# A change to a kernel

A Trainium2 kernel in raw Bass. Each change is traced through the code before it is run; then its result is given, and at the end why.

## The inputs

From the reference program:

~~~python
D_MODEL = 1024
BATCH = 1
SEQ = 256
DEPTH = 2
CHUNK = 64
N_A_LAYERS = DEPTH // 2
N_B_LAYERS = DEPTH - N_A_LAYERS
HEAD_DIM = 64
MIX_WIDTH = D_MODEL
MEM_HEADS = 4
MEM_WIDTH = MEM_HEADS * HEAD_DIM
MIXER_WIDTH = MIX_WIDTH - MEM_WIDTH
POOL_WINDOWS = (2, 4, 8, 16)
POOL_GROUPS = len(POOL_WINDOWS)
POOL_GROUP_WIDTH = MIXER_WIDTH // POOL_GROUPS
ATTN_HEADS = MIXER_WIDTH // HEAD_DIM
KV_HEADS = 4
GQA_GROUP = ATTN_HEADS // KV_HEADS
WINDOW = 128
WINDOW_CHUNKS = WINDOW // CHUNK
ROT_DIM = HEAD_DIM // 4
ROPE_THETA = 500000.0
D_FF = ((8 * D_MODEL // 3 + 127) // 128) * 128
N_MEM = 256
EPS = 1e-6
NEG_INF = -1e30
kernel_name = 'hybrid_pool_swa_sink_yoco_encoder'
_drawn_inputs = setup_inputs
def setup_inputs(seed: int = 0) -> dict:
    key = jax.random.key(seed)
    ks = jax.random.split(key, 26)
    def nrm(k, shape, fan_in):
        return jax.random.normal(k, shape, jnp.float32) * (fan_in ** -0.5)
    def gain(k, shape):
        return 1.0 + 0.05 * jax.random.normal(k, shape, jnp.float32)
    start = jax.random.randint(ks[2], (BATCH, 1), 0, 4096, dtype=jnp.int32) * CHUNK
    positions = (start + jnp.arange(SEQ, dtype=jnp.int32)[None, :]).astype(jnp.int32)
    return {
        'x': jax.random.normal(ks[0], (BATCH, SEQ, D_MODEL), jnp.float32),
        'mem': jax.random.normal(ks[1], (BATCH, N_MEM, D_MODEL), jnp.float32),
        'positions': positions,
        'ffn1_norm': gain(ks[3], (DEPTH, D_MODEL)),
        'ffn1_w_gate_up': nrm(ks[4], (DEPTH, D_MODEL, 2 * D_FF), D_MODEL),
        'ffn1_w_down': nrm(ks[5], (DEPTH, D_FF, D_MODEL), D_FF),
        'mix_norm': gain(ks[6], (DEPTH, D_MODEL)),
        'w_in': nrm(ks[7], (DEPTH, D_MODEL, MIX_WIDTH), D_MODEL),
        'w_out': nrm(ks[8], (DEPTH, MIX_WIDTH, D_MODEL), MIX_WIDTH),
        'pool_w': nrm(ks[9], (N_A_LAYERS, POOL_GROUPS, POOL_GROUP_WIDTH, POOL_GROUP_WIDTH), POOL_GROUP_WIDTH),
        'pool_scale': gain(ks[10], (N_A_LAYERS, MIXER_WIDTH)),
        'attn_q_norm': gain(ks[11], (N_B_LAYERS, HEAD_DIM)),
        'attn_sinks': 0.5 * jax.random.normal(ks[12], (N_B_LAYERS, ATTN_HEADS), jnp.float32),
        'kv_norm': gain(ks[13], (D_MODEL,)),
        'w_kv': nrm(ks[14], (D_MODEL, 2 * KV_HEADS * HEAD_DIM), D_MODEL),
        'k_norm': gain(ks[15], (HEAD_DIM,)),
        'mem_norm': gain(ks[16], (DEPTH, D_MODEL)),
        'w_mem_kv': nrm(ks[17], (DEPTH, D_MODEL, 2 * MEM_WIDTH), D_MODEL),
        'mem_q_norm': gain(ks[18], (DEPTH, HEAD_DIM)),
        'mem_k_norm': gain(ks[19], (DEPTH, HEAD_DIM)),
        'ffn2_norm': gain(ks[20], (DEPTH, D_MODEL)),
        'ffn2_w_gate_up': nrm(ks[21], (DEPTH, D_MODEL, 2 * D_FF), D_MODEL),
        'ffn2_w_down': nrm(ks[22], (DEPTH, D_FF, D_MODEL), D_FF),
    }
def setup_inputs(seed=0):
    import zlib
    import numpy as np
    out = dict(_drawn_inputs(seed))
    spreads = {}
    factors = {'attn_q_norm': 8.0,
     'attn_sinks': 8.0,
     'kv_norm': 7.912,
     'k_norm': 8.0,
     'mem_norm': 8.0,
     'mem_q_norm': 8.0,
     'mem_k_norm': 8.0}
    for name, (base, spread) in spreads.items():
        noise = np.random.default_rng([zlib.crc32(name.encode()), seed]).standard_normal(out[name].shape)
        drawn = base * np.exp(spread * noise) if base else spread * noise
        out[name] = __import__('jax').numpy.asarray(drawn.astype(out[name].dtype))
    for name, factor in factors.items():
        out[name] = (out[name] * factor).astype(out[name].dtype)
    return out
~~~

## The kernel

This version passes the check below. Parts that the changes do not touch are left out, as marked.

~~~python
from contextlib import ExitStack
import numpy as np
import concourse.bass as bass
from concourse import mybir
F32 = mybir.dt.float32
F32R = mybir.dt.float32r
I32 = mybir.dt.int32
ALU = mybir.AluOpType
ACT = mybir.ActivationFunctionType
AX = mybir.AxisListType
P = 128
D = 1024
S = 256
NT = S // P
KC = D // P
# ... lines 16 to 19 left out
MIXER = 768
# ... lines 21 to 28 left out
CHUNK = 64
ROT = HD // 4
RH = ROT // 2
EPS = 1e-6
# ... lines 33 to 39 stand in the diff
TR_BANK = 6
FIRST_BANKS = ((SUM_BANK, SUM_BANK + 1), (SUM_BANK + 2, SUM_BANK + 3))
RS_BANK = SUM_BANK + 1
KV_BANK = GU_BANK + 2
def two_pi_parts():
    a = np.floor(2 * np.pi * 2 ** 9) / 2 ** 9
    b = np.floor((2 * np.pi - a) * 2 ** 22) / 2 ** 22
    return float(a), float(b), float(2 * np.pi - a - b)
STAGES = [("ffn0", 0), ("mkv0", 2), ("z0b", 2), ("z0a", 2), ("out0", 4), ("ffn1", 0), ("kv", 2),
# ... lines 49 to 86 left out
SPLIT_GAIN = {"H0": 0, "H45": 1, "H2": 4, "H7": 5, "H3": 6, "H8": 7, "K45": 8}
SUMS = ["H0", "M", "H2", "H3", "H45", "H7", "H8"]
TURNS = ["H0", "M", "H2", "Y0", "H3", "H45", "H7", "Y1", "H8"]
SCALES = ["H0", "H2", "H3", "K45", "H45", "H7", "H8"]
SPLITS = ["H0", "M", "H2", "Y0", "H3", "K45", "H45", "H7", "Y1", "H8"]
SPLIT_INTO = {"M": "side", "Y0": "y", "Y1": "y", "K45": "y"}
STEP_OF = {"H0": 0, "H2": 1, "H3": 2, "H45": 3, "H7": 4, "H8": 5}
# ... lines 94 to 96 left out
HEADTS = [("mq0", 7, 1), ("mk0", 6, 0), ("k1", 6, 2), ("mk1", 1, 3)]
# ... lines 98 to 105 left out
ROUND_BANK = (6, 4, 4, 6, 4, 6, 4, 6)
# ... lines 107 to 110 left out
def shape_constants():
    ident = np.eye(P, dtype=np.float32)
# ... lines 113 to 130 left out
def encoder_kernel(nc, a, out):
    with ExitStack() as ctx:
        def sb(name, shape, dt=F32):
            return ctx.enter_context(nc.sbuf_tensor(name, shape, dt))
        def sem(name):
            return ctx.enter_context(nc.semaphore(name))
        ps = ctx.enter_context(nc.psum_tensor("ps", [P, 8, 512], F32))
# ... lines 138 to 144 left out
        both = sb("mainT", [P, KC, 2, S], F32R)
        tr_hi = {n: sb(f"{n}T_hi", [P, KC, S], F32R) for n in ("side", "y")}
        tr_lo = {n: sb(f"{n}T_lo", [P, KC, S], F32R) for n in ("side", "y")}
        tr_hi["main"], tr_lo["main"] = both[:, :, 0, :], both[:, :, 1, :]
        zp_hi, zp_lo = (x["y"][:, :, :].rearrange("p k t -> p (k t)")[:, 0:NT * MIXER].rearrange("p (t d) -> p t d", t=NT)
                        for x in (tr_hi, tr_lo))
        gate_up_f = sb("gate_up_f", [P, 2, 2, S])
# ... lines 152 to 160 left out
        kT = sb("kT", [P, KVH, S])
        mkT = sb("mkT", [P, MEMH // 2, S])
        mqT = sb("mqT", [P, MEMH // 2, S])
# ... lines 164 to 168 left out
        qT = shared[:, 0:8 * S].rearrange("p (n t) -> p n t", n=8)
        probs = sb("probs", [P, 2, SOFT])
        pT = sb("pT", [P, 2, SOFT])
        gain_rows = [pT[0:FIRST_GAINS * KC, 0, 0:P], pT[0:(GAINS - FIRST_GAINS) * KC, 0, P:2 * P]]
        squares = probs[:, 1, :]
        rs_rows = pT[:, 1, 0:S]
        pooledT = [kv_sb[0:GC, :, :].rearrange("p t n -> p (t n)").rearrange("p (c t) -> p c t", c=8),
                   kT[0:GC, :, :].rearrange("p h t -> p (h t)").rearrange("p (c t) -> p c t", c=8)]
        ident = sb("ident", [P, P])
# ... lines 178 to 195 left out
        row_max = sb("row_max", [P, 2, 8])
        neg_max = sb("neg_max", [P, 2, 8])
        sink_p = sb("sink_p", [P, 2, 8])
        den = sb("den", [P, 2, 8])
# ... lines 200 to 206 stand in the diff
        gains_landed = [sem(f"gains_landed{g}") for g in range(2)]
# ... lines 208 to 218 stand in the diff
        hi_ready = [sem(f"hi_ready{s}") for s in range(SLOTS)]
        lo_ready = [sem(f"lo_ready{s}") for s in range(SLOTS)]
        weights_used = [sem(f"weights_used{s}") for s in range(SLOTS)]
        row_summed = sem("row_summed")
        row_scaled = sem("row_scaled")
        turned = [[sem(f"turned{t}{b}") for b in range(2)] for t in range(NT)]
        scaled = [[sem(f"scaled{t}{b}") for b in range(2)] for t in range(NT)]
        split_hi = [[sem(f"split_hi{t}{b}") for b in range(2)] for t in range(NT)]
        split_lo = [[sem(f"split_lo{t}{b}") for b in range(2)] for t in range(NT)]
# ... lines 228 to 288 left out
        def sum_of(eng, r, t, b):
# ... lines 290 to 295 left out
            elif t == 0:
# ... lines 297 to 300 left out
            return w[:, 2 * b:2 * b + 2, :]
        def split_no(name):
            return SPLITS.index(name) + 1
        def turn_no(name):
# ... lines 305 to 312 stand in the diff
        def first_gain(k):
            g = SPLIT_GAIN["H0"] * KC + k
            return gain_col[:, g:g + 1]
        def scaled_view(t, b):
            return z[:, t, b * 512:(b + 1) * 512].rearrange("p (k t) -> p k t", k=4)
        def row_scale(name, t):
# ... lines 319 to 331 left out
        def turn_bank(name, t, b):
            return TURN_BANK.get((name, t, b), SUM_BANK + 2 * t + b)
# ... lines 334 to 338 left out
        def score_view(r):
            kind, t, h0, nh, width = ROUNDS[r]
            bank = ROUND_BANK[r]
            return ps[:, bank:bank + 2, 0:nh // 2 * width].rearrange("p w (q k) -> p w q k", k=width)
# ... lines 343 to 362 left out
        def z_bank(l, t, n):
            return (SUM_BANK + t + 2 * (1 - n)) if l == 0 else (GU_BANK if n == 0 else SUM_BANK + 2) + t
        x_dram = a["x"][0].rearrange("(t p) d -> p t d", p=P)
        block = ctx.enter_context(nc.Block())
        @block.sync
        def _(sp):
# ... lines 369 to 375 left out
            def load(unit, b, parts, turn=0):
                s, c = unit
                if not isinstance(turn, int) or c + turn > 0:
                    sp.wait_ge(lo_ready[s], (c + turn) * 2 + (b - 1))
                for dst, src in parts:
                    sp.dma_start(dst, src).then_inc(raw_landed[s][b], 16)
# ... lines 382 to 395 left out
            def load_dense(name, m):
                w = dense[name].rearrange("(k p) n -> p k n", p=P)
                n, j = unit_part(name, m)
                for b in range(2):
                    load(UNIT[name, m], b, [(w_raw[UNIT[name, m][0]][:, kk, :],
                                             w[:, 4 * j + kk, n * 512:(n + 1) * 512]) for kk in (2 * b, 2 * b + 1)])
# ... lines 402 to 406 left out
                    load_dense(name, 1)
            def load_first(k):
                sp.dma_start(w_raw[FIRST_UNIT[k // 4][0]][:, k % 4, :].rearrange("p (j f) -> p j f", j=2),
# ... lines 410 to 425 stand in the diff
            load_first(3)
            for k in range(4, KC):
                load_first(k)
            for name, n in STAGES:
                if n == 0:
                    load_gate_up(name, 1, (1, 0) if name == "ffn0" else (0, 1))
                    if name == "ffn0":
                        sp.dma_start(ycat[:, :, :], a["mem"][0].rearrange("(t p) d -> p t d", p=P)).then_inc(mem_landed, 16)
                    load_down(name, 0)
                    with sp.Fori(2, STEPS) as i:
# ... lines 436 to 445 left out
            for t, b in ((0, 0), (0, 1), (1, 0)):
                sp.wait_ge(h_ready[t][b], 6)
                sp.dma_start(out_dram[:, t, b * 512:(b + 1) * 512],
                             h[:, t, b * 512:(b + 1) * 512]).then_inc(out_landed, 16)
            for e in range(2):
                sp.wait_ge(h_ready[1][1], 6 + e)
                cols = slice(512 + e * 256, 512 + (e + 1) * 256)
                sp.dma_start(out_dram[:, 1, cols], h[:, 1, cols]).then_inc(out_landed, 16)
            sp.wait_ge(out_landed, 16 * (2 * NT + 1))
        @block.gpsimd
        def _(pool):
            step = [0]
            def link(ins):
                step[0] += 1
                ins.then_inc(pool_step, 1)
                pool.wait_ge(pool_step, step[0])
            def row_roots(name):
                for t in range(NT):
                    c = SUMS.index(name) * NT + t
                    pool.wait_ge(row_summed, c + 1)
                    link(nc.gpsimd.tensor_scalar(row_ms[:, c:c + 1], row_ss[:, c:c + 1], 1.0 / D, EPS, ALU.mult, ALU.add))
                    nc.gpsimd.tensor_tensor(row_rs[:, c:c + 1], row_ms[:, c:c + 1], minus_half[:, 0:1],
                                            ALU.pow).then_inc(row_scaled, 1)
            def head_roots(entry):
                name, t = (entry, None) if isinstance(entry, str) else entry
                x = HEADNORMS.index(name)
                cols = slice(0, 8) if t is None else slice(8 * t, 8 * t + 8)
                pool.wait_ge(head_summed, head_no(entry))
                share, eps = (1.0, EPS * HD) if "q" in name else (1.0 / HD, EPS)
                link(nc.gpsimd.tensor_scalar(head_ms[:, x, cols], head_ss[:, x, cols], share, eps, ALU.mult, ALU.add))
# ... lines 476 to 511 left out
            for name, first, n in GAIN_ROWS[1:]:
                src = a[name].rearrange("l (k p) -> (l k) p", p=P) if n == 2 else a[name].rearrange("(k p) -> k p", p=P)
                row = (first - FIRST_GAINS) * KC
                pool.dma_start(gain_rows[1][row:row + n * KC, :], src).then_inc(gains_landed[1], 16)
            row_roots("H0")
# ... lines 517 to 539 left out
        def _(act):
            def high(stage, unit, j, halves=(0, 1), turn=0):
                s, c = unit
                landings = 32 if s == UNIT["ffn0", 1][0] else 0
                for b in halves:
# ... lines 545 to 547 left out
                    if stage not in WEIGHT_GAIN:
                        ins = nc.scalar.copy(half(w_hi[s], b), half(w_raw[s], b))
                    else:
                        for kk in (2 * b, 2 * b + 1):
                            g = WEIGHT_GAIN[stage] * KC + 4 * j + kk
                            ins = nc.scalar.activation(w_hi[s][:, kk, :], w_raw[s][:, kk, :], ACT.Copy,
                                                       scale=gain_col[:, g:g + 1])
                    ins.then_inc(hi_ready[s], 1)
            def high_first(k):
                s, _ = FIRST_UNIT[k // 4]
                act.wait_ge(first_landed[k], 16)
                nc.scalar.copy(w_hi[s][:, k % 4, :], w_raw[s][:, k % 4, :]).then_inc(hi_ready[s] if k % 2 else first_hi, 1)
            def high_unit(name, m, halves=(0, 1)):
                high(name, UNIT[name, m], unit_part(name, m)[1], halves)
            def row_sum(name, t):
                src = ycat if name == "M" else h
                c = SUMS.index(name) * NT + t
# ... lines 565 to 573 stand in the diff
                if c > 0:
                    act.wait_ge(row_summed, c)
                nc.scalar.activation(squares, src[:, t, :], ACT.Square,
                                     accum_out=row_ss[:, c:c + 1]).then_inc(row_summed, 1)
            def split(name, t, b):
                if name in SCALES:
                    act.wait_ge(scaled[t][b], scale_no(name, t, b))
                    src = scaled_view(t, b)
                else:
                    act.wait_ge(turned[t][b], turn_no(name))
                    src = turned_view(name, t, b)
                nc.scalar.copy(tr_hi[SPLIT_INTO.get(name, "main")][:, 4 * b:4 * b + 4, t * P:(t + 1) * P],
                               src).then_inc(split_hi[t][b], 1)
            def parts(f, c, fb):
                if fb == 0:
                    act.wait_ge(gu_done, f * STEPS + c + 1)
                elif isinstance(c, int) and (f, c) == (0, 0):
# ... lines 591 to 596 left out
                nc.scalar.copy(gate_up_f[:, :, fb, :],
                               ps[:, GU_BANK + 2 * fb:GU_BANK + 2 * fb + 2, S:2 * S]).then_inc(parts_copied, 1)
# ... lines 599 to 601 left out
            def scale_rows(f):
                act.wait_ge(rs_turned, f + 1)
                nc.scalar.copy(rs_rows, ps[:, RS_BANK, 0:S]).then_inc(rs_ready, 1)
            def actT_high(f, c):
                s, used = UNIT[f"ffn{f}", "down"]
                act.wait_ge(act_ready, (f * STEPS + c) * 2 + 2)
                if not isinstance(c, int) or c > 0:
# ... lines 609 to 628 stand in the diff
                e0 = f * STEPS
                def first_step():
                    if f == 0:
                        parts(f, 0, 0)
# ... lines 633 to 635 left out
                        nc.scalar.copy(gain_col[:, FIRST_GAINS * KC:GAINS * KC],
                                       ps[:, RS_BANK, S:S + (GAINS - FIRST_GAINS) * KC]).then_inc(gains_ready, 1)
# ... lines 638 to 695 left out
            def head_copy(y):
                name, bank, g = HEADTS[y]
# ... lines 698 to 705 left out
                nc.scalar.activation(dst[:, :, :].rearrange("p n t -> p (n t)"), src, ACT.Copy,
                                     scale=head_gain_col[:, g:g + 1]).then_inc(headT_ready, 1)
            def query_copy(n, t):
# ... lines 709 to 712 left out
                if n == 0:
                    ins = nc.scalar.activation(dst, src, ACT.Copy, scale=head_gain_col[:, 4:5])
                else:
                    nc.scalar.activation(dst[:, 0:2, :], src[:, 0:2, :], ACT.Copy, scale=head_gain_col[:, 4:5])
                    ins = nc.scalar.activation(dst[:, 2:4, :], src[:, 2:4, :], ACT.Copy, scale=head_gain_col[:, 5:6])
                ins.then_inc(qT_ready, 1)
            def z_copy(l, n, t):
# ... lines 720 to 724 left out
                scale, src, cols = row_scale(norm, t), ps[:, z_bank(l, t, n), :], slice(n * 512, (n + 1) * 512)
                if l == 0 and n == 0:
                    ins = nc.scalar.activation(zp_hi[:, t, cols], src, ACT.Copy, scale=scale)
                elif l == 0:
                    nc.scalar.activation(z[:, t, MIXER:D], src[:, MIXER - 512:512], ACT.Copy, scale=scale)
                    ins = nc.scalar.activation(zp_hi[:, t, 512:MIXER], src[:, 0:MIXER - 512], ACT.Copy, scale=scale)
                else:
                    ins = nc.scalar.activation(z[:, t, cols], src, ACT.Copy, scale=scale)
                ins.then_inc(z_ready, 1)
# ... lines 734 to 742 left out
            def exponentials(r):
# ... lines 744 to 750 left out
                for n, w, q, head in slots(r):
                    ins = nc.scalar.activation(probs_view(r)[:, n, :], score_view(r)[:, w, q, :], ACT.Exp,
                                               bias=neg_max[:, r % 2, n:n + 1], scale=scale_view(r)[:, head:head + 1],
                                               accum_out=den[:, r % 2, n:n + 1])
                    if q == nh // 2 - 1:
                        ins.then_inc(probs_ready, 1)
            act.dma_start(ident[:, :], a["c_ident"]).then_inc(ident_landed, 16)
            act.dma_start(gain_rows[0], a["ffn1_norm"].rearrange("l (k p) -> (l k) p", p=P)).then_inc(gains_landed[0], 16)
            act.wait_ge(ones_ready, 1)
            nc.scalar.activation(table_scratch[:, :], table_scratch[:, :], ACT.Silu)
# ... lines 761 to 775 stand in the diff
            row_sum("H0", 0)
            high("ffn0", UNIT["ffn0", 1], 1, (0,), turn=1)
            row_sum("H0", 1)
            def sines():
# ... lines 780 to 801 left out
            ffn(0, "H0", "H2")
# ... lines 803 to 816 left out
            for i, c in enumerate(POOL_PAIRS):
                act.wait_ge(pooled_done, i + 1)
                pair = ps[0:GC, SUM_BANK + i, :].rearrange("p (c t n) -> p c t n", c=2, t=NT)
                for t in range(NT):
                    nc.scalar.copy(pooledT[t][:, 2 * c:2 * c + 2, :], pair[:, :, t, :]).then_inc(pooled_ready, 1)
# ... lines 822 to 836 left out
            for t in range(NT):
                product_done(act, t, kv_done, 1, UNIT["kv", 1])
                act.wait_ge(row_scaled, row_scaled_no("H45", t))
                nc.scalar.activation(kv_sb[:, t, :], ps[:, KV_BANK + t, :], ACT.Copy,
                                     scale=row_scale("H45", t)).then_inc(kv_ready, 1)
# ... lines 842 to 880 left out
        def _(dve):
            step_count = [0]
            def link(ins):
                step_count[0] += 1
                ins.then_inc(dve_step, 1)
                dve.wait_ge(dve_step, step_count[0])
            def low(stage, unit, j, halves=(0, 1), turn=0):
                s, c = unit
                for b in halves:
                    dve.wait_ge(hi_ready[s], (c + turn) * 2 + (b + 1))
                    if stage not in WEIGHT_GAIN:
                        ins = nc.vector.tensor_tensor(half(w_lo[s], b), half(w_raw[s], b), half(w_hi[s], b).bitcast(F32),
                                                      ALU.subtract)
                    else:
                        for kk in (2 * b, 2 * b + 1):
                            g = WEIGHT_GAIN[stage] * KC + 4 * j + kk
                            ins = nc.vector.scalar_tensor_tensor(
                                out=w_lo[s][:, kk, :], in0=w_raw[s][:, kk, :], scalar=gain_col[:, g:g + 1],
                                in1=w_hi[s][:, kk, :].bitcast(F32), op0=ALU.mult, op1=ALU.subtract)
                    ins.then_inc(lo_ready[s], 1)
            def low_first(k):
                s, _ = FIRST_UNIT[k // 4]
                if k % 2:
                    dve.wait_ge(hi_ready[s], k % 4 // 2 + 1)
                else:
                    dve.wait_ge(first_hi, k // 2 + 1)
                nc.vector.tensor_tensor(w_lo[s][:, k % 4, :], w_raw[s][:, k % 4, :], w_hi[s][:, k % 4, :].bitcast(F32),
                                        ALU.subtract).then_inc(lo_ready[s] if k % 2 else first_lo, 1)
            def low_unit(name, m, halves=(0, 1)):
                low(name, UNIT[name, m], unit_part(name, m)[1], halves)
            def scale(name, t, b):
                g = SPLIT_GAIN[name] * KC + 4 * b
                dve.wait_ge(turned[t][b], turn_no(name))
                if name == "H45":
                    dve.wait_ge(split_lo[t][b], split_no("K45"))
                    dve.wait_ge(split_hi[t][b], split_no("K45"))
                nc.vector.tensor_tensor(scaled_view(t, b), turned_view(name, t, b),
                                        gain_col[:, g:g + 4].unsqueeze(2).to_broadcast([P, 4, P]),
                                        ALU.mult).then_inc(scaled[t][b], 1)
            def split(name, t, b):
                dest = SPLIT_INTO.get(name, "main")
                hi = tr_hi[dest][:, 4 * b:4 * b + 4, t * P:(t + 1) * P]
                lo = tr_lo[dest][:, 4 * b:4 * b + 4, t * P:(t + 1) * P]
# ... lines 924 to 957 stand in the diff
            def adds(f, c, fb):
                bank = GU_BANK + 2 * fb
                n = (f * STEPS + c) * 2 + (fb + 1)
                dve.wait_ge(parts_copied, n)
                nc.vector.tensor_tensor(silu_g[:, fb, :], ps[:, bank, 0:S], silu_g[:, fb, :],
                                        ALU.add).then_inc(gate_summed, 1)
                nc.vector.tensor_tensor(act_f[:, fb, :], ps[:, bank + 1, 0:S], act_f[:, fb, :],
                                        ALU.add).then_inc(up_summed, 1)
            def gate_scale(f, c, fb):
# ... lines 967 to 969 left out
                nc.vector.tensor_tensor(silu_g[:, fb, :], silu_g[:, fb, :], rs_rows, ALU.mult).then_inc(gate_ready, 1)
# ... lines 971 to 973 left out
            def gated(f, c, fb):
                dve.wait_ge(silu_ready, (f * STEPS + c) * 2 + (fb + 1))
                nc.vector.scalar_tensor_tensor(out=act_f[:, fb, :], in0=act_f[:, fb, :], scalar=0.5,
                                               in1=silu_g[:, fb, :], op0=ALU.mult, op1=ALU.mult).then_inc(act_ready, 1)
            def act_low(dst, e):
                dve.wait_ge(actT_hi_ready, e + 1)
                hi = actT_hi if dst is actT_lo else endT_hi
                nc.vector.tensor_tensor(dst[:, :, :, :].rearrange("p c t n -> p (c t n)"),
                                        act_f[:, :, :].rearrange("p c n -> p (c n)"),
                                        hi[:, :, :, :].rearrange("p c t n -> p (c t n)").bitcast(F32),
                                        ALU.subtract).then_inc(actT_lo_ready, 1)
            def residual(r, norm, t, b):
# ... lines 986 to 991 left out
                nc.vector.scalar_tensor_tensor(out=part, in0=ps[:, SUM_BANK + 2 * t + b, :], scalar=weight, in1=part,
                                               op0=ALU.mult, op1=ALU.add).then_inc(h_ready[t][b], 1)
            def ffn(f, norm, after, behind=None):
# ... lines 995 to 1047 left out
                if after is None:
                    residual(r, norm, 0, 0)
                    part = h[:, 1, 512:1024]
                    nc.vector.scalar_tensor_tensor(out=part, in0=ps[:, SUM_BANK + 3, :], scalar=row_scale(norm, 1),
                                                   in1=part, op0=ALU.mult, op1=ALU.add).then_inc(last_added, 1)
# ... lines 1053 to 1055 left out
                    for e in range(2):
                        dve.wait_ge(last_done, e + 1)
                        part = h[:, 1, 512 + e * 256:512 + (e + 1) * 256]
                        nc.vector.scalar_tensor_tensor(out=part, in0=ps[:, GU_BANK + e, 0:256],
                                                       scalar=row_scale(norm, 1), in1=part,
                                                       op0=ALU.mult, op1=ALU.add).then_inc(h_ready[1][1], 1)
# ... lines 1062 to 1077 left out
            def kv_copy(dst, done, ready, base, name, norm, bank, t):
                product_done(dve, t, done, base // NT + 1, UNIT[name, 1])
                dve.wait_ge(row_scaled, row_scaled_no(norm, t))
                nc.vector.tensor_scalar(dst[:, t, :], ps[:, bank + t, :], row_scale(norm, t), None,
                                        ALU.mult).then_inc(ready, 1)
# ... lines 1083 to 1107 left out
            def query_turn(n, t):
# ... lines 1109 to 1112 left out
                turn_pairs(v, 8, slice(t, t + 1), rot["q"]).then_inc(q_ready, 1)
# ... lines 1114 to 1119 left out
            def gained_tables():
                dve.wait_ge(rope_ready, 1)
                for first, i in ((0, 0), (8, 1)):
                    for place, (table, half_no) in enumerate(((6, 0), (7, 1), (6, 1), (7, 0))):
                        g = rot_gain[:, i, half_no * RH:(half_no + 1) * RH].unsqueeze(1).to_broadcast([P, NT, RH])
                        ins = nc.vector.tensor_tensor(rope[:, first + place, :, :], rope[:, table, :, :], g, ALU.mult)
# ... lines 1126 to 1150 left out
            def maxima(r):
# ... lines 1152 to 1161 left out
                if kind == "band":
# ... lines 1163 to 1166 left out
                    nc.vector.tensor_scalar(neg, mx, -1.0, None, ALU.mult).then_inc(max_ready, 1)
                else:
                    nc.vector.scalar_tensor_tensor(out=slot_order(neg), in0=slot_order(mx), scalar=-1.0, in1=scale_of,
                                                   op0=ALU.mult, op1=ALU.mult).then_inc(max_ready, 1)
# ... lines 1171 to 1184 left out
            def output(r):
# ... lines 1186 to 1188 left out
                nc.vector.tensor_tensor(
                    ycat[:, t, base:base + nh * HD].rearrange("p (q w d) -> p q w d", w=2, d=HD),
                    ps[:, ROUND_BANK[r], 0:nh * HD].rearrange("p (q w d) -> p q w d", w=2, d=HD),
                    den[:, r % 2, 0:nh].rearrange("p (w q) -> p q w", w=2).unsqueeze(3).to_broadcast([P, nh // 2, 2, HD]),
                    ALU.mult).then_inc(o_ready, 1)
            def pool_split_out(name, after):
# ... lines 1195 to 1198 left out
                scale(after, 0, 0)
# ... lines 1200 to 1202 left out
                scale(after, 1, 0)
                residual(r, None, 0, 1)
                split(after, 1, 0)
                scale(after, 0, 1)
# ... lines 1207 to 1210 left out
            def attention_split_out(name, after):
# ... lines 1212 to 1220 left out
                scale(after, 1, 0)
                scale(after, 0, 1)
                split(after, 1, 0)
                split(after, 0, 1)
                residual(r, None, 1, 1)
                low_unit(name, 1, (0,))
# ... lines 1227 to 1246 stand in the diff
            low_first(7)
            ffn(0, "H0", "H2")
            def pool_output(t):
                for g in range(GROUPS):
                    dve.wait_ge(pool_y_done, t + 1)
                    nc.vector.scalar_tensor_tensor(
                        out=ycat[:, t, g * GW:(g + 1) * GW],
                        in0=ps[:, SUM_BANK + 2 * t + g // 2, (g % 2) * GW:(g % 2 + 1) * GW],
                        scalar=inv_count[:, t, g:g + 1], in1=pool_scale[:, g * GW:(g + 1) * GW],
                        op0=ALU.mult, op1=ALU.mult).then_inc(pool_y_ready, 1)
            def pool_low(n, t):
                cols = slice(0, 512) if n == 0 else slice(512, MIXER)
                dve.wait_ge(row_scaled, row_scaled_no("H2", t))
                dve.wait_ge(z_ready, Z_ORDER.index((0, n)) * NT + t + 1)
                nc.vector.scalar_tensor_tensor(out=zp_lo[:, t, cols], in0=ps[:, z_bank(0, t, n), 0:cols.stop - cols.start],
                                               scalar=row_scale("H2", t), in1=zp_hi[:, t, cols].bitcast(F32),
                                               op0=ALU.mult, op1=ALU.subtract).then_inc(pool_lo_ready, 1)
# ... lines 1264 to 1309 left out
            def keys():
# ... lines 1311 to 1317 left out
                for t in range(NT):
                    ins = nc.vector.tensor_copy(twice_keys[:, t, :, :, :],
                                                head_view("k1")[:, t, :, :].unsqueeze(2).to_broadcast([P, KVH, 2, HD]))
                ins.then_inc(head_ready, 1)
# ... lines 1322 to 1329 left out
            mkv1 = (mkv_sb, mkv_done, mkv_ready, NT, "mkv1", "M", SUM_BANK)
# ... lines 1331 to 1370 left out
        def _(pe):
            def turn(name, src, t, b):
                for k in range(4):
                    c = (4 * b + k) * P
# ... lines 1375 to 1388 stand in the diff
            def turn_mem(t, b):
                if (t, b) == (0, 0):
                    pe.wait_ge(mem_landed, 16)
                elif (t, b) == (0, 1):
# ... lines 1393 to 1395 left out
            def turn_scales(f, norm):
                pe.wait_ge(row_scaled, row_scaled_no(norm, NT - 1))
                for t in range(NT):
                    mm = pe.transpose(ps[:, RS_BANK, t * P:(t + 1) * P], row_scale(norm, t).to_broadcast([P, P]), ident[:, :])
# ... lines 1400 to 1402 left out
            def long_product(units, k, fb, j, tokens=slice(0, S), start=False, stop=False):
                cols = slice(j * FB + fb * P, j * FB + (fb + 1) * P)
                return pe.matmul(gate_sums(fb, j)[:, :, tokens], w_hi[units[k // 4][0]][:, k % 4, cols],
                                 both[:, k, :, tokens], start=start, stop=stop)
            def short_product(units, k, fb, j, tokens=slice(0, S)):
                cols = slice(j * FB + fb * P, j * FB + (fb + 1) * P)
                return pe.matmul(gate_sums(fb, j)[:, 0, tokens], w_lo[units[k // 4][0]][:, k % 4, cols],
                                 both[:, k, 0, tokens], start=False, stop=False)
            def gate_products(units, k, fb, tile, start, stop):
                tokens = slice(0, S) if tile is None else slice(tile * P, (tile + 1) * P)
# ... lines 1413 to 1421 left out
                    mm = short_product(units, k, fb, j, tokens)
                return mm
            def first_high(k, blocks):
# ... lines 1425 to 1434 stand in the diff
                        pe.wait_ge(first_hi, k // 2 + 1)
                for fb in blocks:
                    for j in range(2):
                        cols = slice(j * FB + fb * P, j * FB + (fb + 1) * P)
                        pe.matmul(ps[:, GU_BANK + 2 * fb + j, :], w_hi[s][:, k % 4, cols],
                                  both[:, k, :, :].rearrange("p c t -> p (c t)"), start=k == 0, stop=False)
            def first_low(k, blocks):
# ... lines 1442 to 1447 left out
                for fb in blocks:
                    for j in range(2):
                        cols = slice(j * FB + fb * P, j * FB + (fb + 1) * P)
                        mm = pe.matmul(ps[:, GU_BANK + 2 * fb + j, 0:S], w_lo[s][:, k % 4, cols], both[:, k, 0, :],
                                       start=False, stop=k == KC - 1)
                if blocks[-1] == 1 and k % 2 == 1:
                    mm.then_inc(weights_used[s], 1)
                if blocks == (0,) and k == KC - 1:
# ... lines 1456 to 1459 left out
            def first_step():
# ... lines 1461 to 1464 left out
                turn_h("H0", 0, 1)
                turn_h("H0", 1, 1)
# ... lines 1467 to 1471 left out
                for fb in range(2):
                    for k in range(5, KC):
                        first_piece(k, (fb,))
                pe.wait_ge(gains_landed[1], 16 * (len(GAIN_ROWS) - 1))
                pe.transpose(ps[:, RS_BANK, S:S + (GAINS - FIRST_GAINS) * KC], gain_rows[1],
                             ident[0:(GAINS - FIRST_GAINS) * KC, 0:(GAINS - FIRST_GAINS) * KC]).then_inc(gains_turned, 1)
                turn_scales(0, "H0")
# ... lines 1479 to 1482 left out
            def product(units, turn, t, dst, src, split_name, wait_src, hook=None, chunks=range(KC)):
                for k in chunks:
                    s, c = units[k // 4]
                    kk = k % 4
                    if hook is not None:
                        hook(k)
                    if wait_src and kk == 0:
                        pe.wait_ge(split_lo[t][k // 4], split_no(split_name))
                    if t == 0 and kk % 2 == 0:
                        pe.wait_ge(lo_ready[s], (c + turn) * 2 + (kk // 2 + 1))
# ... lines 1493 to 1507 left out
            def ffn(f, norm, after, first_hook=None):
# ... lines 1509 to 1549 left out
                def first_gate_up(hook):
# ... lines 1551 to 1554 left out
                    for t in range(NT):
                        pe.wait_ge(split_lo[t][0], split_no(norm))
# ... lines 1557 to 1567 left out
                    for t in range(NT):
                        pe.wait_ge(split_lo[t][1], split_no(norm))
# ... lines 1570 to 1626 left out
                if f == 0:
                    for t in range(NT):
                        for b in range(2):
                            pe.wait_ge(split_lo[t][b], split_no("M"))
# ... lines 1631 to 1653 left out
            def turn_heads(y):
                name, bank, _ = HEADTS[y]
# ... lines 1656 to 1802 left out
            pe.transpose(ps[:, TR_BANK, 0:FIRST_GAINS * KC], gain_rows[0],
                         ident[0:FIRST_GAINS * KC, 0:FIRST_GAINS * KC]).then_inc(gains_turned, 1)
# ... lines 1805 to 1845 left out
            pe.wait_ge(split_lo[0][1], split_no("Y0"))
            out_part(0, 0, 1, 0)
            out_part(0, 1, 0, 0)
            pe.wait_ge(split_lo[1][1], split_no("Y0"))
# ... lines 1850 to 1933 left out
            pe.wait_ge(split_lo[0][1], split_no("Y1"))
# ... lines 1935 to 1955 left out
~~~

## The check

Each version is built for the chip and then run in the instruction-level simulator with its race detector on. The run must end, and the outputs must be finite and agree with the reference within bounds. A version can fail by a data race, a semaphore race, a deadlock, NaN or inf, wrong values, a read of memory that it has not written, or a refusal by the build. The simulator fills memory that was never written with NaN and refuses most reads of bytes that still belong to an earlier tile.

## Change 1, to the kernel above

~~~diff
--- before.py
+++ after.py
@@ -33,7 +33,7 @@
 NEG_INF = -1e30
 SM_SCALE = HD ** -0.5
 SLOTS = 3
-WARM_PRODUCTS = (6, 4)
+WARM_PRODUCTS = (6, 2)
 MAGIC = 1.5 * 2.0 ** 23
 SUM_BANK = 0
 GU_BANK = 4
@@ -200,7 +200,7 @@
         warm = probs[:, 0, 0:256].bitcast(mybir.dt.bfloat16)
         table_scratch = sb("table_scratch", [P, 1])
         gain_col = sb("gain_col", [P, GAINS * KC])
-        x_landed = [[sem(f"x_landed{t}{b}") for b in range(2)] for t in range(NT)]
+        x_landed = [sem(f"x_landed{t}") for t in range(NT)]
         mem_landed = sem("mem_landed")
         consts_landed = sem("consts_landed")
         ident_landed = sem("ident_landed")
@@ -208,11 +208,10 @@
         gains_turned = sem("gains_turned")
         gains_ready = sem("gains_ready")
         first_landed = [sem(f"first_landed{k}") for k in range(KC)]
-        first_x_landed = [sem(f"first_x_landed{t}") for t in range(NT)]
+        first_x_landed = [sem(f"first_x_landed{part}") for part in range(2)]
         first_turned = [sem(f"first_turned{t}") for t in range(NT)]
-        first_scaled = sem("first_scaled")
-        first_x_hi = [sem(f"first_x_hi{t}") for t in range(NT)]
-        first_x_lo = [sem(f"first_x_lo{t}") for t in range(NT)]
+        first_x_hi = sem("first_x_hi")
+        first_x_lo = sem("first_x_lo")
         first_hi = sem("first_hi")
         first_lo = sem("first_lo")
         raw_landed = [[sem(f"raw_landed{s}{b}") for b in range(2)] for s in range(SLOTS)]
@@ -305,8 +304,11 @@
             return TURNS.index("H45" if name == "K45" else name) + 1
         def scale_no(name, t, b):
             return SCALES.index(name) + 1 - (b == 0)
-        def first_half(part):
-            return slice(2 * part, 2 * part + 2)
+        def first_split(hi, k, t):
+            n = 2 * k + t + 1
+            if k < 3:
+                return (first_x_hi if hi else first_x_lo), n
+            return (split_hi if hi else split_lo)[t][0], split_no("H0")
         def first_turned_view(t, part):
             k = 2 * part
             return ps[:, FIRST_BANKS[t][part], k * P:(k + 2) * P].rearrange("p (k t) -> p k t", k=2)
@@ -410,16 +412,14 @@
                              w_gu["ffn0"][:, k, :, 0:FB]).then_inc(first_landed[k], 16)
             def load_x(t, b):
                 sp.dma_start(h[:, t, b * 512:(b + 1) * 512],
-                             x_dram[:, t, b * 512:(b + 1) * 512]).then_inc(x_landed[t][b], 16)
-            def load_first_x(t, part):
+                             x_dram[:, t, b * 512:(b + 1) * 512]).then_inc(x_landed[t], 16)
+            def load_first_x(part):
                 c = slice(part * 256, (part + 1) * 256)
-                sp.dma_start(h[:, t, c], x_dram[:, t, c]).then_inc(first_x_landed[t] if part == 0 else x_landed[t][0], 16)
-            load_first_x(0, 0)
-            load_first_x(1, 0)
+                sp.dma_start(h[:, :, c], x_dram[:, :, c]).then_inc(first_x_landed[part], 16)
+            load_first_x(0)
             load_first(0)
-            load_first_x(0, 1)
-            load_first_x(1, 1)
             load_first(1)
+            load_first_x(1)
             load_x(0, 1)
             load_first(2)
             load_x(1, 1)
@@ -565,9 +565,9 @@
                 if name == "M":
                     act.wait_ge(mem_landed, 16)
                 elif name == "H0":
-                    act.wait_ge(first_x_landed[t], 16)
-                    act.wait_ge(x_landed[t][0], 16)
-                    act.wait_ge(x_landed[t][1], 16)
+                    act.wait_ge(first_x_landed[0], 16)
+                    act.wait_ge(first_x_landed[1], 16)
+                    act.wait_ge(x_landed[t], 16)
                 else:
                     act.wait_ge(h_ready[t][0], STEP_OF[name])
                     act.wait_ge(h_ready[t][1], STEP_OF[name])
@@ -609,20 +609,13 @@
                     act.wait_ge(weights_used[s], (used + c) * 2)
                 nc.scalar.copy(actT_hi[:, :, :, :].rearrange("p c t n -> p (c t n)"),
                                act_f[:, :, :].rearrange("p c n -> p (c n)")).then_inc(actT_hi_ready, 1)
-            def split_first(part):
-                act.wait_ge(first_scaled, part + 1)
-                nc.scalar.copy(tr_hi["main"][:, first_half(part), 0:P], scaled_view(0, 0)[:, first_half(part), :]).then_inc(
-                    first_x_hi[0] if part == 0 else split_hi[0][0], 1)
-            def split_gained(part):
-                if part == 0:
-                    act.wait_ge(first_turned[1], 1)
+            def split_gained(k, t):
+                if k < 2:
+                    act.wait_ge(first_turned[t], 1)
                 else:
-                    act.wait_ge(turned[1][0], turn_no("H0"))
-                for kk in range(2):
-                    k = 2 * part + kk
-                    ins = nc.scalar.activation(tr_hi["main"][:, k, P:S], first_turned_view(1, part)[:, kk, :], ACT.Copy,
-                                               scale=first_gain(k))
-                ins.then_inc(first_x_hi[1] if part == 0 else split_hi[1][0], 1)
+                    act.wait_ge(turned[t][0], turn_no("H0"))
+                nc.scalar.activation(tr_hi["main"][:, k, t * P:(t + 1) * P], first_turned_view(t, k // 2)[:, k % 2, :], ACT.Copy,
+                                     scale=first_gain(k)).then_inc(first_split(True, k, t)[0], 1)
             def ffn(f, norm, after, behind=None):
                 name = f"ffn{f}"
                 gate = UNIT[name, "gate"]
@@ -761,15 +754,11 @@
             act.wait_ge(gains_turned, 1)
             nc.scalar.copy(gain_col[:, 0:FIRST_GAINS * KC], ps[:, TR_BANK, 0:FIRST_GAINS * KC]).then_inc(gains_ready, 1)
             act.wait_ge(gains_ready, 1)
-            split_gained(0)
-            split_first(0)
-            high_first(0)
-            high_first(1)
-            split_gained(1)
-            split_first(1)
-            high_first(2)
+            for k in range(4):
+                split_gained(k, 0)
+                split_gained(k, 1)
+                high_first(k)
             split("H0", 0, 1)
-            high_first(3)
             split("H0", 1, 1)
             for k in range(4, KC):
                 high_first(k)
@@ -924,34 +913,12 @@
                 dve.wait_ge(split_hi[t][b], split_no(name))
                 nc.vector.tensor_tensor(lo, scaled_view(t, b) if name in SCALES else turned_view(name, t, b),
                                         hi.bitcast(F32), ALU.subtract).then_inc(split_lo[t][b], 1)
-            def scale_first(part):
-                if part == 0:
-                    dve.wait_ge(first_turned[0], 1)
-                else:
-                    dve.wait_ge(turned[0][0], turn_no("H0"))
-                g = SPLIT_GAIN["H0"] * KC + 2 * part
-                nc.vector.tensor_tensor(scaled_view(0, 0)[:, first_half(part), :], first_turned_view(0, part),
-                                        gain_col[:, g:g + 2].unsqueeze(2).to_broadcast([P, 2, P]),
-                                        ALU.mult).then_inc(first_scaled, 1)
-            def split_first(part):
-                if part == 0:
-                    dve.wait_ge(first_x_hi[0], 1)
-                else:
-                    dve.wait_ge(split_hi[0][0], split_no("H0"))
-                nc.vector.tensor_tensor(tr_lo["main"][:, first_half(part), 0:P], scaled_view(0, 0)[:, first_half(part), :],
-                                        tr_hi["main"][:, first_half(part), 0:P].bitcast(F32), ALU.subtract).then_inc(
-                    first_x_lo[0] if part == 0 else split_lo[0][0], 1)
-            def split_gained(part):
-                if part == 0:
-                    dve.wait_ge(first_x_hi[1], 1)
-                else:
-                    dve.wait_ge(split_hi[1][0], split_no("H0"))
-                for kk in range(2):
-                    k = 2 * part + kk
-                    ins = nc.vector.scalar_tensor_tensor(
-                        out=tr_lo["main"][:, k, P:S], in0=first_turned_view(1, part)[:, kk, :], scalar=first_gain(k),
-                        in1=tr_hi["main"][:, k, P:S].bitcast(F32), op0=ALU.mult, op1=ALU.subtract)
-                ins.then_inc(first_x_lo[1] if part == 0 else split_lo[1][0], 1)
+            def split_gained(k, t):
+                dve.wait_ge(*first_split(True, k, t))
+                nc.vector.scalar_tensor_tensor(
+                    out=tr_lo["main"][:, k, t * P:(t + 1) * P], in0=first_turned_view(t, k // 2)[:, k % 2, :],
+                    scalar=first_gain(k), in1=tr_hi["main"][:, k, t * P:(t + 1) * P].bitcast(F32), op0=ALU.mult,
+                    op1=ALU.subtract).then_inc(first_split(False, k, t)[0], 1)
             def scaled_split(name, t, b):
                 scale(name, t, b)
                 split(name, t, b)
@@ -1227,20 +1194,17 @@
                 scaled_split(after, 1, 1)
                 low_unit(name, 1, (1,))
             dve.wait_ge(gains_ready, 1)
-            scale_first(0)
-            split_gained(0)
-            split_first(0)
-            low_first(0)
-            low_first(1)
-            scale_first(1)
-            split_gained(1)
-            split_first(1)
+            for k in range(3):
+                split_gained(k, 0)
+                split_gained(k, 1)
+                low_first(k)
+            split_gained(3, 0)
+            split_gained(3, 1)
             scale("H0", 0, 1)
-            low_first(2)
             scale("H0", 1, 1)
+            low_first(3)
             split("H0", 0, 1)
             split("H0", 1, 1)
-            low_first(3)
             low_first(4)
             low_first(5)
             low_first(6)
@@ -1375,14 +1339,14 @@
                     mm = pe.transpose(ps[:, turn_bank(name, t, b), k * P:(k + 1) * P], src[:, t, c:c + P], ident[:, :])
                 mm.then_inc(turned[t][b], 1)
             def turn_first(t, part):
-                pe.wait_ge(first_x_landed[t] if part == 0 else x_landed[t][0], 16)
+                pe.wait_ge(first_x_landed[part], 16)
                 for kk in range(2):
                     k = 2 * part + kk
                     mm = pe.transpose(first_turned_view(t, part)[:, kk, :], h[:, t, k * P:(k + 1) * P], ident[:, :])
                 mm.then_inc(first_turned[t] if part == 0 else turned[t][0], 1)
             def turn_h(name, t, b):
                 if name == "H0":
-                    pe.wait_ge(x_landed[t][b], 16)
+                    pe.wait_ge(x_landed[t], 16)
                 else:
                     pe.wait_ge(h_ready[t][b], STEP_OF[name])
                 turn(name, h, t, b)
@@ -1425,10 +1389,10 @@
                 s, _ = FIRST_UNIT[k // 4]
                 if blocks[0] == 0:
                     for t in range(NT):
-                        if k == 0:
-                            pe.wait_ge(first_x_lo[t], 1)
-                        elif k in (2, 4):
-                            pe.wait_ge(split_lo[t][k // 4], split_no("H0"))
+                        if k < 4:
+                            pe.wait_ge(*first_split(False, k, t))
+                        elif k == 4:
+                            pe.wait_ge(split_lo[t][1], split_no("H0"))
                     if k % 2:
                         pe.wait_ge(hi_ready[s], k % 4 // 2 + 1)
                     else:
~~~

### Trace

1. Hunks, in order.
 - `WARM_PRODUCTS` goes from (6, 4) to (6, 2).
 - `x_landed` becomes one semaphore per t. `first_x_landed` is now indexed by part. `first_x_hi` and `first_x_lo` become single counters, and `first_scaled` goes.
 - `first_half` goes and `first_split(hi, k, t)` arrives. It returns a semaphore and a count.
 - Sync: `load_first_x(part)` moves both token tiles of `h` in one DMA, and the issue order changes.
 - ACT: `row_sum` gets new waits. `split_first` goes and `split_gained(k, t)` handles one chunk of 128 columns. The opening order changes.
 - DVE: `scale_first` and `split_first` go, `split_gained(k, t)` replaces them, and the order of `low_first` and `scale` changes.
 - PE: `turn_first`, `turn_h` and `first_high` get new waits.

2. Loads. For part 0, `c` is 0:256, so `h[:, :, c]` and `x_dram[:, :, c]` are both [128, 2, 256]. Part 1 covers 256:512, and `load_x(t, 1)` covers 512:1024. Every column of both tiles is written once.
 `first_x_landed[part]` takes one DMA of 16 and is waited at 16. `x_landed[t]` takes one DMA of 16 and is waited at 16. None of these semaphores has two DMAs in flight, so the warning about shared counts does not apply to them.
 `row_sum` reads all of `h[:, t, :]` and waits for both parts and `x_landed[t]`. That covers 0:1024. `turn_h("H0", t, 1)` reads 512:1024 and `x_landed[t]` is exactly that load.

3. Do the counter values match the issue order? On ACT the loop gives (0,0), (0,1), (1,0), (1,1), (2,0), (2,1), incrementing `first_x_hi` to 1..6. `n = 2 * k + t + 1` gives the same 1..6. For k = 3, `split_hi[t][0]` rises to 1, which is `split_no("H0")` = 0 + 1.
 DVE issues the same order and raises `first_x_lo` to 1..6, then `split_lo[t][0]` to 1. Each counter has one incrementing engine, whose queue the Trainium skill's page "PSUM — Partial Sum Buffer" calls strict FIFO, so a given value names a given instruction. No foreign increment can meet a wait.

4. PE waits. `first_high(k)` with k = 0 waits `first_x_lo` at 1 and 2, k = 1 at 3 and 4, k = 2 at 5 and 6, and k = 3 waits `split_lo[t][0]` at 1. The products read `both[:, k, :, :]`, whose high part precedes the low one by `dve.wait_ge(*first_split(True, k, t))`. k = 4 waits `split_lo[t][1]` at 1, as before. The data read are covered chunk by chunk.

5. Removed scaling. Tile 0 formerly went through `scaled_view(0, 0)` in `z`. Now both high and low come from PSUM with `first_gain(k)`, so high is x·g rounded and low is x·g − high. The values agree with the former tile 1 path. `scale_no(name, t, b)` already subtracts one for b = 0, so `scaled[t][0]` never counted H0 and the later numbers stand.
 The DVE instruction has one PSUM tensor input, one SBUF tensor input and a [P, 1] pointer. That is legal. `gain_col` is written before `gains_ready`, on which both engines wait.

6. Could the new orders lock? DVE: `low_first(2)` waits `first_hi` at 2, raised by ACT's `high_first(2)` in trip k = 2, which needs only loads and `turned[t][0]`. `split_gained(3, t)` needs ACT trip 3. `scale("H0", 0, 1)` waits for PE's turn. The old DVE order needed that turn before `low_first(2)`, so PE does not place it behind a piece that needs chunk 2's low weights, and the new order supplies more beforehand.
 `low_first(3)` needs `high_first(3)`, which ACT issues before `split("H0", 0, 1)`; that split then waits `scaled[0][1]`, already issued by DVE. No cycle is visible.

7. PSUM banks. `first_turned_view(t, part)` uses `FIRST_BANKS[t][part]`, so part 0 lies in bank 0 (t = 0) and bank 2 (t = 1), and part 1 in banks 1 and 3. Chunks k = 0 and k = 1 of a tile therefore share a bank. All 128 partitions are read, so they share every quadrant.
 Question: can ACT and DVE read one bank at once? DVE's read of chunk (0,0) in bank 0 starts when `first_x_hi` reaches 1. ACT goes on with (0,1) in bank 2, `high_first(0)`, then (1,0), again in bank 0. ACT's (1,0) waits only `first_turned[0]` at 1, met long before. Nothing on ACT waits for `first_x_lo`.
 So DVE's (0,0) and ACT's (1,0) both read bank 0 with no ordering. The same holds for DVE's (0,1) and ACT's (1,1) in bank 2, and for (2,t) against (3,t) in banks 1 and 3. Distance in time usually comes from `high_first`, but that is timing, not order.

8. Did the former code have this overlap? Formerly DVE's `scale_first(0)` read bank 0 alone while ACT read bank 2. ACT incremented `first_x_hi[1]` only after both chunks of bank 2, then moved to bank 3. DVE read bank 2 after that increment. No bank was read by two engines without order. Per-chunk signalling breaks this.
 The Trainium skill's PSUM page says two engines on one bank and quadrant at once raise `PSUM_COLLISION`, reads against reads included, and disjoint columns do not help. The finding stands under the chip's rule. Whether the check's detector counts read pairs is not shown.

9. PE writing the next turns. `turn_h("H0", 0, 1)` reuses a bank among 0..3 or another from `TURN_BANK`; that table and the head of `first_step` are left out. Formerly one `first_x_lo[t]` covered both chunks of part 0, and `first_high(2)` covered both chunks of part 1. Now `first_high(0)` covers only chunk 0 and `first_high(2)` only chunk 2. If the turn relied on either of those waits, chunk 1 or chunk 3 would still be unread when PE overwrites the bank. The deciding lines are hidden, so this stays open and would also be an unordered access.

10. Fewer warm products only shorten throwaway work; the printed lines show no count tied to them.

11. Weighing. Loads, counts, values and waits on SBUF close. The open fault is step 7: ACT's high split of the second chunk in a bank against DVE's low split of the first, with no semaphore from DVE back to ACT. Step 9 would add a write against a read. The forecast is a data race as a PSUM bank conflict; a pass remains quite possible if read pairs are not counted and the hidden turns come after piece 1.

Verdict before the run: it fails with a data race (chance of passing: 46 in 100).

### Result

The version failed with a data race.

~~~text
PsumBankConflict: PSUM bank conflict (core 0): Activation READ(ps) and the earlier DVE READ(ps) both use PSUM bank 0, partitions 0-31, and nothing orders them: the earlier instruction is DVE instruction #1 and engine Activation is only synchronized with DVE instructions through #0.
Prior Instruction I-1994 : DVE TensorScalarPtr wait:S[first_x_hi]>=1 out=[dt.float32r@mainT_set+256:[[4096, 128], [1, 128]]] in=[dt.float32@ps_set:[[4096, 128], [1, 128]], dt.float32@gain_col_set:[[72, 128], [1, 1]], dt.float32@mainT_set:[[4096, 128], [1, 128]]] op0=AluOpType.mult reverse0=False op1=AluOpType.subtract reverse1=False apply_transpose=False is_tensor_scalar_addr=False is_scalar_tensor_tensor=True is_tensor_tensor_scan=False negate_second_output=False  update:S[first_x_lo]++1
Current Instruction I-890 : ACT Activation wait:S[first_turned0]>=1 out=[dt.float32r@mainT_set+512:[[4096, 128], [1, 128]]] in=[dt.float32@ps_set+128:[[4096, 128], [1, 128]], 0, dt.float32@gain_col_set+1:[[72, 128], [1, 1]], 0] func=ActivationFunctionType.Copy  update:S[first_x_hi]++1
~~~

## Trying a fix

Step 7 already found it: the Activation read at `ps_set+128` is ACT's `split_gained(1, 0)`, waiting only `first_turned0`. DVE instruction #1, gated by `first_x_hi` at 1, is chunk 0 in bank 0. Odd chunks need DVE's preceding release. Step 9's likely slip, a turn over unread chunks, is guarded too.

~~~diff
--- before.py
+++ after.py
@@ -615,4 +615,6 @@
                 else:
                     act.wait_ge(turned[t][0], turn_no("H0"))
+                if k % 2:
+                    act.wait_ge(*first_split(False, k - 1, t))
                 nc.scalar.activation(tr_hi["main"][:, k, t * P:(t + 1) * P], first_turned_view(t, k // 2)[:, k % 2, :], ACT.Copy,
                                      scale=first_gain(k)).then_inc(first_split(True, k, t)[0], 1)
@@ -1348,4 +1350,8 @@
                 if name == "H0":
                     pe.wait_ge(x_landed[t], 16)
+                    for u in range(NT):
+                        if turn_bank(name, t, b) in FIRST_BANKS[u]:
+                            part = FIRST_BANKS[u].index(turn_bank(name, t, b))
+                            pe.wait_ge(*first_split(False, 2 * part + 1, u))
                 else:
                     pe.wait_ge(h_ready[t][b], STEP_OF[name])
~~~

ACT waits `first_x_lo` at 1, 2, 5 and 6 before its odd chunks, so each shared bank passes from DVE back to ACT. Those DVE splits need only earlier ACT work, so no cycle forms. The PE guard waits for the last chunk read of the bank it overwrites; it would lock only if a hidden line turned part 1 after `turn_h`, which is unlikely. Hidden first-step lines remain the main risk. Chance of passing: 85 in 100.

The patched version passed the check.

The pass confirms that the two waits together clear the check; the patched version was not run on a chip. The ACT wait cures the fault by adding a missing order. It gives up the overlap of ACT's odd-chunk split with DVE's split of the preceding chunk in that bank. The PE guard guesses at left-out lines, as its "likely slip" says, and no run tested it alone, so it may be redundant.

## Why change 1 failed

The rule that decides the case, from the Trainium skill's page on PSUM, is that no two engines may touch one bank and quadrant at once, reads against reads included. Before the change, ACT signalled only after reading both chunks of a bank for tile 1, and DVE alone read tile 0's banks.

A chip can be harmed too: that page measured the ScalarE-read with VectorE-read pair raising the error on 20 of 20 overlapping executes, readers mostly getting wrong data. Whether these two reads meet in time was not run.

The trace in hindsight. Step 7 decided it, with step 8 showing what had protected the old code. The result settles the doubt that step 8 raised: the checker does count two reads. The other pairs of step 7, in bank 2 and in banks 1 and 3, follow from the same code but are not named by the message.

Step 9 stays open for the failing version, since `TURN_BANK` and the head of `first_step` are left out; step 6's place for PE's turn is likewise inferred from the old order. In the patched version `turn_h` waits for DVE's read of the last chunk in any of the `FIRST_BANKS` that it overwrites, whichever bank the table gives. The pass does not show whether that guard was needed.

To carry over. When a handoff between two engines is split from a whole PSUM bank to parts of it, check whether the producer's next access to that same bank in the same quadrants, even a read, is ordered after the consumer's access to the earlier part.
